# A change to a kernel

A Trainium2 kernel in raw Bass. Each change is traced through the code before it is run; then its result is given, and at the end why.

## The inputs

From the reference program:

~~~python
D_MODEL = 1024
BATCH = 1
SEQ = 1024
DEPTH = 2
CHUNK = 64
N_MIXERS = 2
EPS = 1e-6
A_HEADS = 16
A_HEAD_DIM = 64
A_Q_RANK = 256
A_KV_RANK = 128
IDX_HEADS = 8
IDX_DIM = 64
TOPK_MAX = 256
Q_BLOCK = 128
A_PROJ = A_Q_RANK + A_KV_RANK + IDX_DIM + IDX_HEADS
B_HEAD = 64
B_HEADS = D_MODEL // B_HEAD
DECAY_RANK = 64
AAA_RANK = 64
GATE_RANK = 128
GN_EPS = 64e-5
D_FF = 2816
CONV_W = 3
N_A = (DEPTH + 1) // 2
N_B = DEPTH // 2
kernel_name = 'hybrid_dsa_rwkv7_convffn_adaln'
_drawn_inputs = setup_inputs
def setup_inputs(seed: int = 0) -> dict:
    key = jax.random.key(seed)
    ks = iter(jax.random.split(key, 48))
    f32 = jnp.float32
    D = D_MODEL
    H, dh, C = A_HEADS, A_HEAD_DIM, A_KV_RANK
    def nrm(shape, scale):
        return jax.random.normal(next(ks), shape, f32) * scale
    def gain(shape):
        return 1.0 + nrm(shape, 0.05)
    return {
        'x': nrm((BATCH, SEQ, D), 1.0),
        'c': nrm((BATCH, D), 1.0),
        'ada_w': nrm((DEPTH, D, 6 * D), 0.5 * D ** -0.5),
        'ada_b': nrm((DEPTH, 6 * D), 0.02),
        'norm_mix': gain((DEPTH, D)),
        'norm_ffn': gain((DEPTH, D)),
        'norm_final': gain((D,)),
        'a_w_in': nrm((N_A, D, A_PROJ), D ** -0.5),
        'a_q_norm': gain((N_A, A_Q_RANK)),
        'a_kv_norm': gain((N_A, C)),
        'a_kidx_g': gain((N_A, IDX_DIM)),
        'a_kidx_b': nrm((N_A, IDX_DIM), 0.02),
        'a_w_uq': nrm((N_A, A_Q_RANK, H * dh), A_Q_RANK ** -0.5),
        'a_w_qi': nrm((N_A, A_Q_RANK, IDX_HEADS * IDX_DIM), A_Q_RANK ** -0.5),
        'a_w_uk': nrm((N_A, H, C, dh), C ** -0.5),
        'a_w_uv': nrm((N_A, H, C, dh), C ** -0.5),
        'a_w_o': nrm((N_A, H * dh, D), (H * dh) ** -0.5),
        'b_mu': jax.random.uniform(next(ks), (N_B, 6, D), f32),
        'b_w_r': nrm((N_B, D, D), D ** -0.5),
        'b_w_k': nrm((N_B, D, D), D ** -0.5),
        'b_w_v': nrm((N_B, D, D), D ** -0.5),
        'b_w_o': nrm((N_B, D, D), D ** -0.5),
        'b_w0': nrm((N_B, D), 0.5),
        'b_w1': nrm((N_B, D, DECAY_RANK), D ** -0.5),
        'b_w2': nrm((N_B, DECAY_RANK, D), 0.5 * DECAY_RANK ** -0.5),
        'b_a0': nrm((N_B, D), 0.1),
        'b_a1': nrm((N_B, D, AAA_RANK), D ** -0.5),
        'b_a2': nrm((N_B, AAA_RANK, D), 0.5 * AAA_RANK ** -0.5),
        'b_g1': nrm((N_B, D, GATE_RANK), D ** -0.5),
        'b_g2': nrm((N_B, GATE_RANK, D), GATE_RANK ** -0.5),
        'b_k_k': 0.85 + nrm((N_B, D), 0.05),
        'b_k_a': gain((N_B, D)),
        'b_r_k': nrm((N_B, B_HEADS, B_HEAD), 0.1),
        'b_gn_g': gain((N_B, D)),
        'b_gn_b': nrm((N_B, D), 0.02),
        'f_w_up': nrm((DEPTH, D, 2 * D_FF), D ** -0.5),
        'f_conv_w': nrm((DEPTH, CONV_W, 2 * D_FF), 0.6),
        'f_conv_b': nrm((DEPTH, 2 * D_FF), 0.02),
        'f_w_down': nrm((DEPTH, D_FF, D), D_FF ** -0.5),
    }
def setup_inputs(seed=0):
    import zlib
    import numpy as np
    out = dict(_drawn_inputs(seed))
    spreads = {}
    factors = {'a_q_norm': 2.908,
     'a_kv_norm': 6.264,
     'a_kidx_b': 5.265,
     'b_w1': 4.368,
     'b_w2': 4.084,
     'b_a0': 5.909,
     'b_k_k': 200.0,
     'b_k_a': 5.175,
     'b_gn_g': 27.645,
     'b_gn_b': 38.073,
     'f_conv_b': 6.689,
     'norm_ffn': 4.375}
    for name, (base, spread) in spreads.items():
        noise = np.random.default_rng([zlib.crc32(name.encode()), seed]).standard_normal(out[name].shape)
        drawn = base * np.exp(spread * noise) if base else spread * noise
        out[name] = __import__('jax').numpy.asarray(drawn.astype(out[name].dtype))
    for name, factor in factors.items():
        out[name] = (out[name] * factor).astype(out[name].dtype)
    return out
~~~

## The kernel

This version passes the check below. Parts that the changes do not touch are left out, as marked.

~~~python
from collections import namedtuple
from contextlib import ExitStack
import concourse.bass as bass
from concourse import mybir
F32 = mybir.dt.float32
F32R = mybir.dt.float32r
U8 = mybir.dt.uint8
ACT = mybir.ActivationFunctionType
ALU = mybir.AluOpType
AX_X = mybir.AxisListType.X
P = 128
S = 1024
D = 1024
KT = D // P
TT = S // P
HALF = 512
NH = S // HALF
CHUNK = 64
EPS = 1e-6
GN_EPS = 64e-5
A_HEADS, A_DH = 16, 64
Q_RANK, KV_RANK = 256, 128
IDX_HEADS, IDX_DIM = 8, 64
TOPK = 256
A_PROJ = Q_RANK + KV_RANK + IDX_DIM + IDX_HEADS
D_FF = 2816
FT = D_FF // P
CONV_W = 3
FF_TILES = 2
PARTS = FT // FF_TILES
UNSELECTED = 1e30
INADMISSIBLE = -2e38
TAKEN = -3e38
PARAM_ROWS = [
# ... lines 35 to 42 left out
def param_columns():
    col, at, rows = {}, 0, []
    for tile in PARAM_ROWS:
        here = 0
        for name, n in tile:
            col[name] = at + here
            here += n
        rows.append((at, here))
        at += here
    return col, rows, at
PCOL, PTILES, NPCOL = param_columns()
class Kern:
    pass
def alloc(k, stack):
    nc = k.nc
    k.sb = lambda name, shape, dt=F32: stack.enter_context(nc.sbuf_tensor(name, shape, dt))
    k.sem = lambda name: stack.enter_context(nc.semaphore(name))
# ... lines 60 to 66 left out
    k.ps = [stack.enter_context(nc.psum_tensor(f"ps{i}", [P, S], F32)) for i in range(4)]
# ... lines 68 to 74 left out
    k.w_used = k.sem("w_used")
    k.stage_done = k.sem("stage_done")
    k.stages = 0
    k.blocks = 0
    k.landed = [0, 0]
    k.parts = {"pe": [], "act": [], "dve": [], "pool": [], "sp": []}
# ... lines 81 to 83 left out
def mod_col(layer, which, t=0):
    return layer * 48 + which * KT + t
def stage_end(k):
    k.stages += 1
    n = 3 * k.stages
    for name in ("pe", "act", "dve"):
        def barrier(eng, n=n):
            eng.drain().then_inc(k.stage_done, 1)
            eng.wait_ge(k.stage_done, n)
        k.parts[name].append(barrier)
    return n
def passes3(pe, out, w_hi, w_lo, x_hi, x_lo, first, last):
    pe.matmul(out, w_hi, x_hi, start=first, stop=False)
    pe.matmul(out, w_hi, x_lo, start=False, stop=False)
    return pe.matmul(out, w_lo, x_hi, start=False, stop=last)
def split_block(k, pool, s, kts, b):
    for n, tiles in enumerate((slice(0, kts // 2), slice(kts // 2, kts))):
        raw, hi = k.w_raw[s][:, tiles, :], k.w_hi[s][:, tiles, :]
        one = k.ones[:, 0:1].unsqueeze(2).to_broadcast([P, kts // 2, P])
        pool.tensor_tensor(hi, raw, one, ALU.mult).then_inc(k.w_hi_done, 1)
        pool.wait_ge(k.w_hi_done, b * 2 + (n + 1))
        pool.tensor_tensor(k.w_lo[s][:, tiles, :], raw, hi.bitcast(F32), ALU.subtract
                           ).then_inc(k.w_split if n else k.w_half, 1)
def stream_loop(k, trips, blocks, extra=None):
    b0, landed0, count = k.blocks, list(k.landed), len(blocks)
    def load(sp, i):
        for n, (source, kts) in enumerate(blocks):
            if extra:
                extra(sp, i, n)
            sp.wait_ge(k.w_split, i * count + (b0 + n + 1))
            sp.dma_start(k.w_raw[n % 2][:, 0:kts, :], source(i)).then_inc(k.w_landed[n % 2], 16)
    def split(pool, i):
        for n, (_, kts) in enumerate(blocks):
            s, b = n % 2, i * count + (b0 + n)
            pool.wait_ge(k.w_landed[s], i * (8 * count) + (landed0[s] + 16 * (n // 2) + 16))
            pool.wait_ge(k.w_used, b + 1)
            split_block(k, pool, s, kts, b)
    def sp_part(sp):
        if trips is None:
            load(sp, 0)
        else:
            with sp.Fori(0, trips) as i:
                load(sp, i)
    def pool_part(pool):
        if trips is None:
            split(pool, 0)
        else:
            with pool.Fori(0, trips) as i:
                split(pool, i)
# ... lines 133 to 139 left out
def stream_weights(k, count, source):
    return stream_loop(k, count // 2, [(lambda i, s=s: source(i, s), KT) for s in range(2)])
# ... lines 142 to 147 left out
    def sp_part(sp):
        for n, pieces in enumerate(blocks):
            sp.wait_ge(k.w_split, b0 + n + 1)
            for c0, c1, src in pieces:
                sp.dma_start(k.w_raw[n % 2][:, :, c0:c1], src).then_inc(k.w_landed[n % 2], 16)
    def pool_part(pool):
        for n in range(len(blocks)):
            pool.wait_ge(k.w_landed[n % 2], waits[n])
            pool.wait_ge(k.w_used, b0 + n + 1)
            split_block(k, pool, n % 2, KT, b0 + n)
# ... lines 158 to 162 left out
def block_done(k, eng, b):
    eng.wait_ge(k.w_used, b + 3)
def wait_split(k, pe, b, kt=None, kts=KT):
    if kt == 0:
        pe.wait_ge(k.w_half, b + 1)
    elif kt is None or kt == kts // 2:
        pe.wait_ge(k.w_split, b + 3)
def setup_stage(k, a):
    nc = k.nc
    RING = 8
    sems, owned = ExitStack(), []
    def sem(name):
        owned.append(sems.enter_context(nc.semaphore(name)))
        return owned[-1]
    with ExitStack() as st:
        sb = lambda name, shape, dt=F32: st.enter_context(nc.sbuf_tensor(name, shape, dt))
# ... lines 179 to 241 left out
    def pool_part(pool):
        pool.sem_inc(k.w_split, 2)
        pool.memset(k.ident[:, :], 0.0).then_inc(const_ready, 1)
        pool.memset(k.ones[:, :], 1.0).then_inc(const_ready, 1)
        pool.wait_ge(const_ready, 2)
        pool.affine_select(out=k.ident[:, :], in_=k.ident[:, :], compare_op=ALU.not_equal, fill=1.0, base=0,
                           pattern=[[-1, P]], channel_multiplier=1).then_inc(const_ready, 1)
# ... lines 249 to 274 left out
    def act_part(act):
        act.wait_ge(par_done, 1)
        act.activation(cact[:, :], k.pc[:, PCOL["c"]:PCOL["c"] + KT], ACT.Silu).then_inc(c_act, 1)
        for g in range(0, 2 * KT, 2):
            bank = g % 6
            act.wait_ge(x_t, g + 1)
            act.activation(k.h[:, g // 2, 0:HALF], k.ps[1 + bank // 2][:, (bank % 2) * HALF:(bank % 2 + 1) * HALF],
                           ACT.Copy).then_inc(x_act, 1)
# ... lines 283 to 312 left out
    def clear(dve):
        for s in owned:
            dve.sem_clear(s)
# ... lines 316 to 318 left out
def norm_stage(k, gain, layer=None, which=None, hi=None, lo=None, plain=None, keep=None):
# ... lines 320 to 325 left out
    with ExitStack() as own:
        st = keep or own
        sq = [st.enter_context(k.nc.sbuf_tensor(f"nm_sq{n}_{i}", [P, S], F32)) for i in range(2)]
        t = [st.enter_context(k.nc.sbuf_tensor(f"nm_t{n}_{i}", [P, S], F32)) for i in range(2)]
        small = st.enter_context(k.nc.sbuf_tensor(f"nm_small{n}", [P, 3, TT], F32))
# ... lines 331 to 335 left out
    def shift(kt):
        c = mod_col(layer, which, kt)
        return k.mod[:, c:c + 1]
    def act_part(act):
        for kt in range(KT):
            if kt >= 2:
                act.wait_ge(nm["sum"], 8 * n + kt - 1)
            act.activation(sq[kt % 2][:, :], k.h[:, kt, :], ACT.Square).then_inc(nm["sq"], 1)
        act.wait_ge(nm["ms"], n + 1)
        act.activation(root, ms, ACT.Sqrt).then_inc(nm["root"], 1)
        if modulated:
            for kt in range(KT):
                act.wait_ge(nm["t"], 8 * n + kt + 1)
                out = hi[:, kt, :] if split else plain(kt)
                act.activation(out, t[kt % 2][:, :], ACT.Identity, bias=shift(kt)).then_inc(nm["hi"], 1)
    def pe_part(pe):
        for kt in range(KT):
            pe.wait_ge(nm["sq"], 8 * n + kt + 1)
            for tt in range(TT):
                last = pe.matmul(sums[:, tt:tt + 1], sq[kt % 2][:, tt * P:(tt + 1) * P], k.ones[:, 0:1],
                                 start=(kt == 0 and tt == 0), stop=(kt == KT - 1), skip_group_check=True)
            last.then_inc(nm["sum"], 1)
        pe.wait_ge(nm["rinv"], n + 1)
        for tt in range(TT):
            last = pe.transpose(bcast[:, tt * P:(tt + 1) * P], rinv[:, tt:tt + 1].to_broadcast([P, P]), k.ident[:, :])
        last.then_inc(nm["bcast"], 1)
# ... lines 362 to 374 left out
        def low(kt):
            dve.wait_ge(nm["hi"], hi0 + kt + 1)
            dve.scalar_tensor_tensor(out=lo[:, kt, :], in0=t[kt % 2][:, :], scalar=shift(kt),
                                     in1=hi[:, kt, :].bitcast(F32), op0=ALU.add, op1=ALU.subtract
                                     ).then_inc(nm["lo"], 1)
        for kt in range(KT):
# ... lines 381 to 394 left out
def ffn_stage(k, a, layer):
# ... lines 396 to 400 left out
    with ExitStack() as st:
        sb = lambda name, shape, dt=F32: st.enter_context(nc.sbuf_tensor(f"{name}_{layer}", shape, dt))
# ... lines 403 to 411 left out
    if layer == 0:
        before = 3 * k.stages
        m_landed = [k.sem(f"m_landed{i}") for i in range(4)]
        m_acc = k.sem("m_acc")
# ... lines 416 to 422 left out
    def up_block(i, q, n):
        return w_up[:, :, bass.ds(i * (2 * FF_TILES * P) + (q * FF_TILES * P + (n // 2) * P + (n % 2) * D_FF), P)]
    def down_block(i, q, m):
        if isinstance(i, int):
            r0 = FF_TILES * (2 * i + q)
            return w_down[:, r0:r0 + FF_TILES, m * P:(m + 1) * P]
        return w_down[:, bass.ds(i * (2 * FF_TILES) + q * FF_TILES, FF_TILES), m * P:(m + 1) * P]
    UPS = 2 * FF_TILES
    STEP = UPS + KT
    def load_mod(sp, w, half, n):
        if half or not isinstance(w, int):
            sp.wait_ge(m_acc, w * KT + (4 * half - 4 + n + 1))
        else:
            sp.wait_ge(k.stage_done, before)
        r0 = (4 * half + n) * P
        sp.dma_start(ada_w[n][:, :], a.ada_w[1, r0:r0 + P, bass.ds(w * D, D)]).then_inc(m_landed[n], 16)
    def dve_mod(dve, w, half):
        for n in range(4):
            dve.wait_ge(m_landed[n], w * 32 + (16 * half + 16))
            kt = 4 * half + n
            if kt == 0:
                dve.tensor_scalar(ada_acc[:, :], ada_w[0][:, :], k.cact[:, 0:1], None, ALU.mult).then_inc(m_acc, 1)
            else:
                dve.wait_ge(m_acc, w * KT + kt)
                dve.scalar_tensor_tensor(out=ada_acc[:, :], in0=ada_w[n][:, :], scalar=k.cact[:, kt:kt + 1],
                                         in1=ada_acc[:, :], op0=ALU.mult, op1=ALU.add).then_inc(m_acc, 1)
    def pe_mod(pe, w):
        pe.wait_ge(m_acc, w * KT + KT)
        for m in range(KT):
            last = pe.matmul(k.ps[3][:, m:m + 1], ada_acc[:, m * P:(m + 1) * P], k.ones[:, 0:1], start=True, stop=True)
        last.then_inc(m_ps, 1)
    def dve_mod_end(dve, w):
        dve.wait_ge(m_ps, w + 1)
        dve.tensor_tensor(k.mod[:, bass.ds(w * KT + 48, KT)], k.ps[3][:, 0:KT],
                          k.pc[:, bass.ds(w * KT + (PCOL["ada_b"] + 48), KT)], ALU.add).then_inc(m_done, 1)
    def first_loads(sp, i, n):
        if layer == 0:
            load_mod(sp, 0, 0, n)
    def loads(sp, i, n):
        if layer == 0 and n % STEP in (5, 7, 9, 11):
            load_mod(sp, i + 1, n // STEP, (n % STEP - 5) // 2)
    b0 = stream_loop(k, None, [(lambda i, n=n: up_block(0, 0, n), KT) for n in range(UPS)], first_loads)
    if layer == 0:
        def second_loads(sp):
            for n in range(4):
                load_mod(sp, 0, 1, n)
# ... lines 469 to 509 left out
    def pe_part(pe):
        pe_up(pe, tiles0, outs0, b0, first=True)
        with pe.Fori(0, PARTS // 2) as i:
            for q in range(2):
                T, O = i * (2 * FF_TILES) + (tiles0 + q * FF_TILES), i * (2 * KT) + (outs0 + q * KT)
                b = i * (2 * STEP) + (b1 + q * STEP)
                pe_up(pe, T + FF_TILES, O, b, mod=i if layer == 0 and q == 1 else None)
                pe_down(pe, T, O, b + UPS, q, T + FF_TILES)
        pe_down(pe, tiles0 + FT - FF_TILES, outs0 + (PARTS - 1) * KT, b2, 0)
        if layer == 0:
            pe.wait_ge(f["resid"], outs0 + PARTS * KT + 4)
            pe_mod(pe, 5)
# ... lines 522 to 553 left out
    def dve_down(dve, b):
        for m in range(KT):
            block_done(k, dve, b + m)
            gate = mod_col(layer, 5, m)
            dve.scalar_tensor_tensor(out=k.h[:, m, :], in0=k.ps[m % 4][:, :], scalar=k.mod[:, gate:gate + 1],
                                     in1=k.h[:, m, :], op0=ALU.mult, op1=ALU.add).then_inc(f["resid"], 1)
    def act_part(act):
        if layer == 0:
            act.sem_inc(f["u_lin"], 4)
        act.wait_ge(f["zero"], 2 * layer + 2)
        act_up(act, 0, 0, tiles0, b0, 0)
        with act.Fori(0, PARTS // 2) as i:
            for q in range(2):
                act_up(act, i, q + 1, i * (2 * FF_TILES) + (tiles0 + (q + 1) * FF_TILES),
                       i * (2 * STEP) + (b1 + q * STEP), 1 - q)
# ... lines 569 to 578 left out
                def between():
                    if q == 0:
                        dve_mod(dve, i, 1)
                    else:
                        dve_mod_end(dve, i)
                        dve_mod(dve, i + 1, 0)
# ... lines 585 to 596 left out
def split_tiles(k, name, src, hi, lo, landed=None):
    hi_done, lo_done = k.sem(name + "_hi_done"), k.sem(name + "_lo_done")
    def act_part(act):
        for kt in range(KT):
            if landed:
                act.wait_ge(landed[kt], 16)
            act.activation(hi[:, kt, :], src[:, kt, :], ACT.Copy).then_inc(hi_done, 1)
    def dve_part(dve):
        for kt in range(KT):
            dve.wait_ge(hi_done, kt + 1)
            dve.tensor_tensor(lo[:, kt, :], src[:, kt, :], hi[:, kt, :].bitcast(F32), ALU.subtract
                              ).then_inc(lo_done, 1)
    k.parts["act"].append(act_part)
    k.parts["dve"].append(dve_part)
    return lo_done
def project_residual(k, name, w, x_hi, x_lo, x_ready, gate_col):
    b0 = stream_weights(k, KT, lambda i, s: w[:, :, bass.ds(i * (2 * P) + s * P, P)])
    resid = k.sem(name + "_resid")
    def pe_part(pe):
        with pe.Fori(0, KT // 2) as i:
            for s in range(2):
                pe.wait_ge(resid, i * 2 + (s + 1))
                for kt in range(KT):
                    wait_split(k, pe, i * 2 + (b0 + s), kt)
                    pe.wait_ge(x_ready, kt + 1)
                    for n in range(NH):
                        cols = slice(n * HALF, (n + 1) * HALF)
                        last = passes3(pe, k.ps[s][:, cols], k.w_hi[s][:, kt, :], k.w_lo[s][:, kt, :],
                                       x_hi[:, kt, cols], x_lo[:, kt, cols], kt == 0, kt == KT - 1)
                last.then_inc(k.w_used, 1)
    def dve_part(dve):
        dve.sem_inc(resid, 2)
        with dve.Fori(0, KT // 2) as i:
            for s in range(2):
                block_done(k, dve, i * 2 + (b0 + s))
                hm = k.h[:, bass.ds(i * 2 + s, 1), :]
                dve.scalar_tensor_tensor(out=hm, in0=k.ps[s][:, :].unsqueeze(1),
                                         scalar=k.mod[:, bass.ds(i * 2 + (s + gate_col), 1)], in1=hm,
                                         op0=ALU.mult, op1=ALU.add).then_inc(resid, 1)
    k.parts["pe"].append(pe_part)
    k.parts["dve"].append(dve_part)
def dsa_stage(k, a):
    nc = k.nc
    perm, early, scratch = ExitStack(), ExitStack(), ExitStack()
    sb = lambda st, name, shape, dt=F32: st.enter_context(nc.sbuf_tensor("d_" + name, shape, dt))
    before = 3 * k.stages
    q_lat = sb(perm, "q_lat", [P, 2, S])
    ckv_t = sb(perm, "ckv_t", [P, S])
# ... lines 645 to 686 left out
    sem = {n: sems.enter_context(nc.semaphore("d_" + n)) for n in (
# ... lines 688 to 704 left out
    m_landed = [sems.enter_context(nc.semaphore(f"d_m_landed{i}")) for i in range(4)]
    def slope(h):
        return 2.0 ** (-8.0 * (h + 1) / A_HEADS)
    def keys(s):
        return (s + 1) * P
    EARLY = 5
    INDEXED = range(TOPK // P, TT)
    def sp_part(sp):
        sp.wait_ge(k.stage_done, before)
        for dst, src in ((w_uq[:, :, :], a.a_w_uq[0].rearrange("(t p) n -> p t n", p=P)),
                         (w_qi[:, :, :], a.a_w_qi[0].rearrange("(t p) n -> p t n", p=P)),
# ... lines 716 to 725 left out
    def pe_mod(pe, w):
        pe.wait_ge(sem["m_acc"], KT * (w + 1))
        if w == 0:
            pe.wait_ge(sem["evac"], 1)
        for m in range(KT):
            last = pe.matmul(k.ps[0][:, HALF + KT * w + m:HALF + KT * w + m + 1],
                             ada_acc[w % 2][:, m * P:(m + 1) * P], k.ones[:, 0:1], start=True, stop=True)
        last.then_inc(sem["m_ps"], 1)
# ... lines 734 to 876 left out
    stage_end(k)
    prep_done = 3 * k.stages
    def banks(s, i):
        return k.ps[(i + i // 2 if s + 2 in INDEXED else i) % 2]
    def pe_step(pe, s):
# ... lines 882 to 908 left out
        for i in range(A_HEADS + 4):
            if i < A_HEADS:
                A = 16 * s + i
# ... lines 912 to 933 left out
            if 0 <= i - 3 < A_HEADS:
                A = 16 * s + i - 3
# ... lines 936 to 944 left out
            if 0 <= i - 2 < A_HEADS:
                A = 16 * s + i - 2
# ... lines 947 to 954 left out
            if 0 <= i - 4 < A_HEADS:
                h = i - 4
                A = 16 * s + h
# ... lines 958 to 962 left out
    def act_step(act, s):
# ... lines 964 to 979 left out
        for i in range(A_HEADS + 4):
            if i < A_HEADS:
                A = 16 * s + i
# ... lines 983 to 1002 left out
            if 0 <= i - 2 < A_HEADS:
                A = 16 * s + i - 2
# ... lines 1005 to 1009 left out
            if 0 <= i - 3 < A_HEADS:
                A = 16 * s + i - 3
# ... lines 1012 to 1020 left out
    def dve_step(dve, s):
# ... lines 1022 to 1027 left out
        def search(r):
            if t0 + r:
                dve.wait_ge(sem["take"], t0 + r)
            dve.max(top8[:, :], w1).then_inc(sem["top"], 1)
            dve.wait_ge(sem["top"], t0 + r + 1)
            dve.match_replace(w1, top8[:, :], w1, TAKEN).then_inc(sem["take"], 1)
# ... lines 1034 to 1038 left out
        for i in range(A_HEADS):
            A = 16 * s + i
# ... lines 1041 to 1064 left out
    def finish_dist(dve, s):
        n, d = keys(s), dist[s % 2]
        dve.wait_ge(sem["dist"], s + 1)
        if s in INDEXED:
            w = work[s % 2][:, 0:n]
            dve.wait_ge(sem["take"], (TOPK // 8) * (s + 1 - TOPK // P))
            dve.tensor_scalar(w, w, (INADMISSIBLE + TAKEN) / 2, UNSELECTED, ALU.is_gt, ALU.mult
                              ).then_inc(sem["unsel"], 1)
            dve.wait_ge(sem["unsel"], s + 1 - TOPK // P)
            dve.tensor_tensor(d[:, 0:n], d[:, 0:n], w, ALU.add).then_inc(sem["mask_d"], 1)
        else:
            dve.memset(d[0:CHUNK, n - CHUNK:n], UNSELECTED).then_inc(sem["mask_d"], 1)
    def pool_step(pool, s):
# ... lines 1078 to 1082 left out
        for i in range(A_HEADS):
            A = 16 * s + i
# ... lines 1085 to 1095 left out
    def pool_attention(pool):
        pool.wait_ge(k.stage_done, prep_done)
        pool.iota(dist[0][:, 0:P], [[-1, P]], base=0, channel_multiplier=1,
                  allow_small_or_imprecise_dtypes=True).then_inc(sem["iota"], 1)
        for s in range(TT):
            pool_step(pool, s)
    def act_attention(act):
        act.wait_ge(sem["iota"], 1)
        act.activation(dist[0][:, 0:P], dist[0][:, 0:P], ACT.Abs).then_inc(sem["dist"], 1)
        for s in range(TT):
            act_step(act, s)
    def dve_attention(dve):
        finish_dist(dve, 0)
        for s in range(TT):
            dve_step(dve, s)
    def pe_attention(pe):
        for s in range(TT):
            pe_step(pe, s)
# ... lines 1114 to 1118 left out
    def clear(dve):
        for s in list(sem.values()) + m_landed:
            dve.sem_clear(s)
# ... lines 1122 to 1126 left out
DECAY_C = 0.6065306597126334
PAIRS = KT
R_, K_, V_, W_, A_, G_ = range(6)
def rwkv_project(k, a, scr):
    nc = k.nc
    st = ExitStack()
    sb = lambda name, shape, dt=F32: st.enter_context(nc.sbuf_tensor("rp_" + name, shape, dt))
    sem = {n: k.sem("rp_" + n) for n in ("zero", "omu", "t", "x", "hi", "lo", "hid", "gh_lo", "ev", "w2", "sec")}
    stored = [k.sem(f"rp_stored{i}") for i in range(2)]
    before = 3 * k.stages
    hn = sb("hn", [P, KT, S + 1])
    omu = sb("omu", [P, 48])
# ... lines 1139 to 1148 left out
    def sp_part(sp):
        sp.wait_ge(k.stage_done, before)
        sp.dma_start(wa2[0:64, :], a.b_w2[0]).then_inc(sem["w2"], 16)
        sp.dma_start(wa2[64:P, :], a.b_a2[0]).then_inc(sem["w2"], 16)
# ... lines 1153 to 1158 left out
        big.append(stream_weights(k, KT, lambda i, s, w=w: v(w)[:, :, bass.ds(i * (2 * P) + s * P, P)]))
    mixes = [(1, None), (4, b0), (5, b0 + 1), (0, b0 + 2), (2, big[0] + KT - 1), (3, big[1] + KT - 1)]
    def x_t(act, j, kt):
        n, c = KT * j + kt, mixes[j][0] * 8 + kt
        if n >= 2:
            act.wait_ge(sem["x"], n - 1)
        act.activation(t[n % 2][:, :], hn[:, kt, 1:S + 1], ACT.Copy, scale=omu[:, c:c + 1]).then_inc(sem["t"], 1)
    def x_act(act, j, kt):
        n, prev = KT * j + kt, mixes[j][1]
        act.wait_ge(sem["x"], n + 1)
        if kt == 0 and prev is not None:
            block_done(k, act, prev)
        act.activation(x_hi[:, kt, :], x[n % 2][:, :], ACT.Copy).then_inc(sem["hi"], 1)
        if kt < KT - 2:
            x_t(act, j, kt + 2)
    def x_ahead(act, j):
        for kt in range(2):
            x_t(act, j, kt)
    def x_dve(dve, j):
        def mixed(kt):
            n, c = KT * j + kt, PCOL["b_mu"] + mixes[j][0] * 8 + kt
            dve.wait_ge(sem["t"], n + 1)
            if n >= 2:
                dve.wait_ge(sem["lo"], n - 1)
            dve.scalar_tensor_tensor(out=x[n % 2][:, :], in0=hn[:, kt, 0:S], scalar=k.pc[:, c:c + 1],
                                     in1=t[n % 2][:, :], op0=ALU.mult, op1=ALU.add).then_inc(sem["x"], 1)
        mixed(0)
        mixed(1)
        for kt in range(KT):
# ... lines 1188 to 1193 left out
    def product(pe, out, slot, j, b):
        for kt in range(KT):
            wait_split(k, pe, b, kt)
            pe.wait_ge(sem["lo"], KT * j + kt + 1)
            for n in range(NH):
                cols = slice(n * HALF, (n + 1) * HALF)
                last = passes3(pe, out[:, cols], k.w_hi[slot][:, kt, :], k.w_lo[slot][:, kt, :],
                               x_hi[:, kt, cols], x_lo[:, kt, cols], kt == 0, kt == KT - 1)
        return last
# ... lines 1203 to 1290 left out
    def dve_part(dve):
        dve.memset(hn[:, :, 0:1], 0.0).then_inc(sem["zero"], 1)
        c = PCOL["b_mu"]
        dve.tensor_scalar(omu[:, :], k.pc[:, c:c + 48], -1.0, 1.0, ALU.mult, ALU.add).then_inc(sem["omu"], 1)
        for j in range(3):
            x_dve(dve, j)
        dve.wait_ge(sem["hid"], 4)
        dve.tensor_tensor(g_lo[:, :], t[0][:, :], g_hi[:, :].bitcast(F32), ALU.subtract).then_inc(sem["gh_lo"], 1)
        for j in range(3, 6):
            x_dve(dve, j)
# ... lines 1301 to 1304 left out
def rwkv_stage(k, a):
    nc = k.nc
    scr = nc.dram_tensor("rwkv_scratch", (6, PAIRS, P, S), F32, kind="Internal").ap()
    yscr = nc.dram_tensor("rwkv_y", (PAIRS, P, S), F32, kind="Internal").ap()
    begin = 3 * k.stages
    st = consts = ExitStack()
    sb = lambda name, shape, dt=F32: st.enter_context(nc.sbuf_tensor("rc_" + name, shape, dt))
# ... lines 1312 to 1315 left out
    heads2 = sb("heads2", [P, 2])
    omka = sb("omka", [P, PAIRS])
    mask = sb("mask", [P, 2 * P])
    const, masks = k.sem("rc_const"), k.sem("rc_masks")
    def pool_const(pool):
        pool.wait_ge(k.stage_done, begin)
        n = [0]
        def done(ins):
            n[0] += 1
            ins.then_inc(const, 1)
            pool.wait_ge(const, n[0])
# ... lines 1327 to 1354 left out
    rwkv_project(k, a, scr)
    before = 3 * k.stages
    st = ExitStack()
    BLK = S // P
# ... lines 1359 to 1391 left out
    y_t = st.enter_context(nc.sbuf_tensor("rc_y_t", [P, KT, S], F32))
    y_hi = st.enter_context(nc.sbuf_tensor("rc_y_hi", [P, KT, S], F32R))
    y_lo = st.enter_context(nc.sbuf_tensor("rc_y_lo", [P, KT, S], F32R))
    st.close()
    def bank(i):
        return k.ps[i // 2][:, (i % 2) * HALF:(i % 2 + 1) * HALF]
    sem = {n: k.sem("rc_" + n) for n in (
        "raw", "g", "store", "omka",
        "sq", "scan", "km1", "km", "cump", "sum", "nmax", "nrec", "nroot", "exp", "bc", "kk", "b", "pend", "out",
        "rkw", "bon_ps", "bon",
# ... lines 1402 to 1405 left out
        sem[n] = [k.sem(f"rc_{n}{x}") for x in range(2)]
    v_ld = [k.sem(f"rc_v_ld{i}") for i in range(2)]
    gn_ld = [k.sem(f"rc_gn_ld{i}") for i in range(2)]
    def dve_const(dve):
        c = PCOL["b_k_a"]
        dve.tensor_scalar(omka[:, :], k.pc[:, c:c + PAIRS], -1.0, 1.0, ALU.mult, ALU.add).then_inc(sem["omka"], 1)
    def sp_part(sp):
        sp.wait_ge(k.stage_done, before)
        for p in range(PAIRS):
            if p:
                sp.wait_ge(sem["out"], 7 * p)
# ... lines 1417 to 1426 left out
            if p >= 2:
                store(sp, p - 2)
            if p >= 1:
                sp.dma_start(g_in[:, :], scr[G_, p - 1, :, :]).then_inc(sem["g"], 16)
        store(sp, PAIRS - 2)
        sp.dma_start(g_in[:, :], scr[G_, PAIRS - 1, :, :]).then_inc(sem["g"], 16)
        store(sp, PAIRS - 1)
    def store(sp, p):
        sp.wait_ge(sem["y"], p + 1)
        sp.dma_start(yscr[p, :, :], g_in[:, :]).then_inc(sem["store"], 16)
        sp.wait_ge(sem["store"], 16 * (p + 1))
    def first(q, n=1):
        return isinstance(q, int) and q < n
    def col(name, q):
        return k.pc[:, bass.ds(q + PCOL[name], 1)]
# ... lines 1442 to 1538 left out
    def heads(t):
        return t.rearrange("p (g n) -> p g n", n=64)
    def flat(t):
        return t[:, :, :].rearrange("p b c -> p (b c)")
# ... lines 1543 to 1562 left out
    def post_act(act, q, u, piece):
        if piece == 1:
            act.wait_ge(sem["var"], q + 1)
            act.activation(sm[:, 7, :], sm[:, 6, :], ACT.Sqrt).then_inc(sem["vroot"], 1)
# ... lines 1567 to 1588 left out
    def post_pe(pe, q, u, piece):
        if piece == 3:
            pe.wait_ge(sem["z"], q + 1)
            pe.wait_ge(sem["bon"], min(q + 3, PAIRS) if isinstance(q, int) else q + 3)
            for tt in range(BLK):
                last = pe.transpose(k.ps[3][:, tt * P:(tt + 1) * P], y_n[u][:, tt, :], k.ident[:, :])
            last.then_inc(sem["tp"], 1)
    def hs(h):
        return slice(64 * h, 64 * h + 64)
    LV = range(1, 6)
    def transposes_pe(pe, p, u, g):
        if g == 0:
            pe.wait_ge(v_ld[u], (p - u) * 8 + 16)
            pe.wait_ge(sem["out"], p * 7 + 7)
        for x in range(2):
            blk = 2 * g + x
            toks = slice(blk * P, (blk + 1) * P)
            for i, src in enumerate((ar[u][:, blk, 0, :], b_e[u][:, toks], k_e[u][:, toks], v_t[u][:, toks])):
                last = pe.transpose(bank(x)[:, i * P:(i + 1) * P], src, k.ident[:, :])
            last.then_inc(sem["t_ps"][x], 1)
# ... lines 1609 to 1653 left out
                    pe.wait_ge(sem["x_up"][x], n * 12 + (2 * lv + 1))
                for h in range(2):
                    out = bank(2 + x)[:, h * 2 * P:(h + 1) * 2 * P]
                    last = pe.matmul(out[:, 0:P], xx[x][:, h, 1, :], z[x][:, h, :], start=True, stop=True)
                    if lv < LV[-1]:
                        last = pe.matmul(out[:, P:2 * P], z[x][:, h, :], xx[x][:, h, 1, :], start=True, stop=True)
                last.then_inc(sem["x_ps"][x], 1)
        for x in range(2):
            pe.wait_ge(sem["up_sb"][x], n + 1)
            pe.wait_ge(sem["x_up"][x], n * 12 + 12)
            for h in range(2):
                last = pe.matmul(bank(4 + x)[:, h * P:(h + 1) * P], xx[x][:, h, 0, :], au[x][:, h, :],
                                 start=True, stop=True)
            last.then_inc(sem["wu_ps"][x], 1)
        for x in range(2):
            pe.wait_ge(sem["wu_sb"][x], n + 1)
            for h in range(2):
                last = pe.matmul(bank(4 + x)[hs(h), 0:P], wu[x][:, 0, hs(h)], gm[x][:, h, 1, :], start=True, stop=True)
            last.then_inc(sem["q_ps"][x], 1)
            for c in range(2):
                if x == 0:
                    out = bank(c)
                else:
                    out = bank(3 + c)
                    if c == 1:
                        pe.wait_ge(sem["q_sb"][0], n + 1)
                rows = hs(c)
                pe.matmul(out[:, 0:P], wu[x][rows, 0, :], bk[x][rows, 0, :], start=True, stop=True)
                pe.matmul(out[:, P:2 * P], bk[x][rows, 0, :], wu[x][rows, 1, :], start=True, stop=False,
                          skip_group_check=True)
                pe.matmul(out[:, P:2 * P], bk[x][rows, 1, :], v_n[u][rows, 2 * g + x, :], start=False, stop=True,
                          skip_group_check=True).then_inc(sem["mg_ps"][x], 1)
            if x == 1:
                pe.wait_ge(sem["q_sb"][1], n + 1)
            y = bank(2) if x == 0 else bank(5)
            for h in range(2):
                pe.matmul(y[:, hs(h)], gm[x][:, h, 1, :], wu[x][:, 1, hs(h)], start=h == 0, stop=False,
                          skip_group_check=True)
                pe.matmul(y[:, hs(h)], gm[x][:, h, 3, :], v_n[u][:, 2 * g + x, hs(h)], start=False, stop=False,
                          skip_group_check=True)
        for x in range(2):
            pe.wait_ge(sem["q_sb"][x], n + 1)
            y = bank(2) if x == 0 else bank(5)
            for c in range(2):
                if x == c == 0 and g == 0:
                    pe.wait_ge(sem["zero"], p + 1)
                else:
                    pe.wait_ge(sem["s_new"], n * 4 + (2 * x + c))
                pe.wait_ge(sem["mg_sb"][x], n * 2 + (c + 1))
                out = bank(c if x == 0 else 3 + c)
                pe.matmul(out[:, 0:P], mg[x][c][:, 0, :], state[c][:, :], start=True, stop=True
                          ).then_inc(sem["s_ps"], 1)
                last = pe.matmul(y[hs(c), 0:P], q_t[x][:, hs(c)], state[c][:, :], start=False, stop=c == 1,
                                 skip_group_check=True)
                if x == 1 and c == 0 and following:
                    transposes_pe(pe, *following)
            last.then_inc(sem["y_ps"][x], 1)
    def group_act(act, p, u, g, between):
        n = p * 4 + g
        for x in range(2):
            blk = 2 * g + x
            act.wait_ge(sem["t_ps"][x], n + 1)
            if g or not first(p):
                act.wait_ge(sem["s_ps"], n * 4)
            if g == 0 and not first(p, 2):
                act.wait_ge(sem["tp"], p)
            act.activation(au[x][:, :, 0:64], bank(x)[:, 0:P].rearrange("p (h n) -> p h n", n=64), ACT.Copy
                           ).then_inc(sem["t_sb"][x], 1)
            act.activation(bk[x][:, :, :].rearrange("p i c -> p (i c)"), bank(x)[:, P:3 * P], ACT.Copy
                           ).then_inc(sem["t_sb"][x], 1)
            act.activation(v_n[u][:, blk, :], bank(x)[:, 3 * P:4 * P], ACT.Copy).then_inc(sem["t_sb"][x], 1)
            for h in range(2):
                act.wait_ge(sem["g_ps"][x], n * 4 + (1 + h))
                act.activation(n_t[x][:, h, :], bank(2 + h)[:, 0:P], ACT.Copy).then_inc(sem["n_sb"][x], 1)
        for x in range(2):
            act.wait_ge(sem["up_ps"][x], n + 1)
            act.activation(au[x][:, :, 64:P], bank(4 + x)[:, 0:P].rearrange("p (h n) -> p h n", n=64), ACT.Copy
                           ).then_inc(sem["up_sb"][x], 1)
        for lv in LV:
            for x in range(2):
                act.wait_ge(sem["z_ps"][x], n * 5 + lv)
                act.activation(z[x][:, :, :].rearrange("p h c -> p (h c)"), bank(x)[:, 0:2 * P], ACT.Copy
                               ).then_inc(sem["z_sb"][x], 1)
        for x in range(2):
            act.wait_ge(sem["wu_ps"][x], n + 1)
            act.activation(wu[x][:, :, :].rearrange("p w (h n) -> p w h n", n=64),
                           bank(4 + x)[:, 0:2 * P].rearrange("p (h w n) -> p w h n", h=2, w=2), ACT.Copy
                           ).then_inc(sem["wu_sb"][x], 1)
        between()
        for x in range(2):
            act.wait_ge(sem["y_ps"][x], n + 1)
            act.activation(y_n[u][:, 2 * g + x, :], (bank(2) if x == 0 else bank(5))[:, 0:P], ACT.Copy
                           ).then_inc(sem["y_sb"][x], 1)
    def group_dve(dve, p, u, g, between):
        n = p * 4 + g
        ident4 = k.ident[:, :].unsqueeze(1).to_broadcast([P, 4, P])
        def lmask(lv, part):
            return level[:, lv, part * P:(part + 1) * P].unsqueeze(1).to_broadcast([P, 2, P])
        for x in range(2):
            if g or not first(p):
                dve.wait_ge(sem["s_ps"], n * 4)
            for h in range(2):
                dve.wait_ge(sem["g_ps"][x], n * 4 + (3 + h))
                dve.tensor_tensor(gm[x][:, h, :, :].rearrange("p (j i) c -> p j i c", i=2),
                                  bank(4 + h).rearrange("p (j i c) -> p j i c", i=2, c=P),
                                  upper[:, :, :].unsqueeze(1).to_broadcast([P, 2, 2, P]), ALU.mult).then_inc(sem["g_sb"][x], 1)
            dve.wait_ge(sem["g_sb"][x], n * 2 + 2)
            dve.wait_ge(sem["n_sb"][x], n * 2 + 2)
            dve.tensor_copy(xx[x][:, :, :, :].rearrange("p h i c -> p (h i) c"), ident4).then_inc(sem["x_up"][x], 1)
            dve.wait_ge(sem["x_up"][x], n * 12 + 1)
            dve.sem_inc(sem["seen"], 1)
            dve.copy_predicated(xx[x][:, :, 0, :], lmask(0, 0), gm[x][:, :, 0, :]).then_inc(sem["x_up"][x], 1)
            dve.copy_predicated(xx[x][:, :, 1, :], lmask(0, 1), n_t[x][:, :, :]).then_inc(sem["x_up"][x], 1)
        between()
        for lv in LV:
            for x in range(2):
                dve.wait_ge(sem["x_ps"][x], n * 5 + lv)
                dve.sem_inc(sem["seen"], 1)
                new = bank(2 + x).rearrange("p (h i c) -> p h i c", h=2, i=2)
                for part in range(1 if lv == LV[-1] else 2):
                    dve.copy_predicated(xx[x][:, :, part, :], lmask(lv, part), new[:, :, part, :]
                                        ).then_inc(sem["x_up"][x], 1)
        for x in range(2):
            dve.wait_ge(sem["q_ps"][x], n + 1)
            dve.tensor_tensor(q_t[x][:, :], bank(4 + x)[:, 0:P], ar[u][:, 2 * g + x, 1, :], ALU.add
                              ).then_inc(sem["q_sb"][x], 1)
            for c in range(2):
                dve.wait_ge(sem["mg_ps"][x], n * 2 + (c + 1))
                out = bank(c) if x == 0 else bank(3 + c)
                dve.tensor_tensor(mg[x][c][:, :, :], out[:, 0:2 * P].rearrange("p (i c) -> p i c", c=P),
                                  diag[:, :].unsqueeze(1).to_broadcast([P, 2, P]), ALU.mult).then_inc(sem["mg_sb"][x], 1)
        if g == 0:
            if not first(p):
                dve.wait_ge(sem["s_new"], n * 4)
            dve.memset(state[0][:, :], 0.0).then_inc(sem["zero"], 1)
            dve.wait_ge(sem["zero"], p + 1)
        for x in range(2):
            for c in range(2):
                e = n * 4 + (2 * x + c)
                if not (x == c == 0 and g == 0):
                    dve.wait_ge(sem["s_new"], e)
                dve.wait_ge(sem["mg_sb"][x], n * 2 + (c + 1))
                if x == c == g == 0:
                    dve.wait_ge(sem["pend"], p + 1)
                blk = 2 * g + x
                dve.scalar_tensor_tensor(out=gp[:, :], in0=state[c][:, :], scalar=p_end[u][:, 2 * blk + c:2 * blk + c + 1],
                                         in1=mg[x][c][:, 1, :], op0=ALU.mult, op1=ALU.add).then_inc(sem["gp"], 1)
                dve.wait_ge(sem["gp"], e + 1)
                dve.wait_ge(sem["s_ps"], e + 1)
                dve.tensor_tensor(state[1 - c][:, :], gp[:, :], bank(c if x == 0 else 3 + c)[:, 0:P], ALU.add
                                  ).then_inc(sem["s_new"], 1)
    def pair(eng, p, u, group, prep, post, do_post=True, do_prep=True):
        for g in range(4):
            def between():
                if do_post and post is post_act:
                    post(eng, p - 1, 1 - u, g)
                if do_prep and prep:
                    prep(eng, p + 1, 1 - u, g)
                if do_post and post and post is not post_act:
                    post(eng, p - 1, 1 - u, g)
            if group is group_pe:
                group(eng, p, u, g, between, (p, u, g + 1) if g < 3 else (p + 1, 1 - u, 0) if do_prep else None)
            elif group:
                group(eng, p, u, g, between)
            else:
                between()
    def whole(eng, group, prep, post):
        if prep:
            for piece in range(4):
                prep(eng, 0, 0, piece)
        if group is group_pe:
            transposes_pe(eng, 0, 0, 0)
        pair(eng, 0, 0, group, prep, post, do_post=False)
        with eng.Fori(0, 3) as i:
            pair(eng, i * 2 + 1, 1, group, prep, post)
            pair(eng, i * 2 + 2, 0, group, prep, post)
        pair(eng, PAIRS - 1, 1, group, prep, post, do_prep=False)
        if post:
            for piece in range(4):
                post(eng, PAIRS - 1, 1, piece)
    def pe_all(pe):
        pe.sem_inc(sem["tp"], 1)
        pe.wait_ge(masks, 1)
        whole(pe, group_pe, prep_pe, post_pe)
    def act_all(act):
        whole(act, group_act, prep_act, post_act)
    def dve_all(dve):
        dve.wait_ge(masks, 1)
        dve.wait_ge(sem["omka"], 1)
        whole(dve, group_dve, prep_dve, post_dve)
    def pool_all(pool):
        whole(pool, None, prep_pool, post_pool)
    k.parts["sp"].append(sp_part)
    k.parts["pool"].append(pool_all)
    k.parts["dve"].append(dve_const)
    k.parts["pe"].append(pe_all)
    k.parts["act"].append(act_all)
    k.parts["dve"].append(dve_all)
    stage_end(k)
    y_back = [k.sem(f"rc_y_back{kt}") for kt in range(KT)]
    blocks_done = 3 * k.stages
    def sp_back(sp):
        sp.wait_ge(k.stage_done, blocks_done)
        for kt in range(KT):
            sp.dma_start(y_t[:, kt, :], yscr[kt, :, :]).then_inc(y_back[kt], 16)
    k.parts["sp"].append(sp_back)
    lo_done = split_tiles(k, "rc_y", y_t, y_hi, y_lo, y_back)
    project_residual(k, "rc", a.b_w_o[0].rearrange("(k p) n -> p k n", p=P), y_hi, y_lo, lo_done, mod_col(1, 2))
    stage_end(k)
    consts.close()
def out_stage(k, a):
    nc = k.nc
    with ExitStack() as st:
        y = st.enter_context(nc.sbuf_tensor("y", [P, KT, S], F32))
        row = [st.enter_context(nc.sbuf_tensor(f"out_row{i}", [P, D], F32)) for i in range(2)]
        norm_stage(k, PCOL["norm_final"], plain=lambda kt: y[:, kt, :])
    n = k.norms - 1
    o_t = k.sem("o_t")
    o_copied = k.sem("o_copied")
    o_stored = [k.sem(f"o_stored{i}") for i in range(2)]
    def pe_part(pe):
        pe.wait_ge(k.nm["t"], KT * (n + 1))
        for tt in range(TT):
            if tt >= 2:
                pe.wait_ge(o_copied, tt - 1)
            for kt in range(KT):
                last = pe.transpose(k.ps[2 + tt % 2][:, kt * P:(kt + 1) * P], y[:, kt, tt * P:(tt + 1) * P],
                                    k.ident[:, :])
            last.then_inc(o_t, 1)
    def act_part(act):
        for tt in range(TT):
            act.wait_ge(o_t, tt + 1)
            if tt >= 2:
                act.wait_ge(o_stored[tt % 2], 16 * (tt // 2))
            act.activation(row[tt % 2][:, :], k.ps[2 + tt % 2][:, :], ACT.Copy).then_inc(o_copied, 1)
    def sp_part(sp):
        for tt in range(TT):
            sp.wait_ge(o_copied, tt + 1)
            sp.dma_start(a.out[0, tt * P:(tt + 1) * P, :], row[tt % 2][:, :]).then_inc(o_stored[tt % 2], 16)
        for i in range(2):
            sp.wait_ge(o_stored[i], 16 * (TT // 2))
    for name, part in (("pe", pe_part), ("act", act_part), ("sp", sp_part)):
        k.parts[name].append(part)
def build(nc, a, stages=("dsa", "ffn0", "rwkv", "ffn1")):
    k = Kern()
    k.nc = nc
    with ExitStack() as stack:
        alloc(k, stack)
        setup_stage(k, a)
        if "dsa" in stages:
            dsa_stage(k, a)
        if "ffn0" in stages:
            ffn_stage(k, a, 0)
        if "rwkv" in stages:
            rwkv_stage(k, a)
        if "ffn1" in stages:
            ffn_stage(k, a, 1)
        out_stage(k, a)
        block = stack.enter_context(nc.Block())
        @block.sync
        def _(eng):
            for part in k.parts["sp"]:
                part(eng)
        @block.gpsimd
        def _(eng):
            for part in k.parts["pool"]:
                part(eng)
        @block.tensor
        def _(eng):
            for part in k.parts["pe"]:
                part(eng)
        @block.scalar
        def _(eng):
            for part in k.parts["act"]:
                part(eng)
        @block.vector
        def _(eng):
            for part in k.parts["dve"]:
                part(eng)
_INS = ['x', 'c', 'ada_w', 'ada_b', 'norm_mix', 'norm_ffn', 'norm_final',
        'a_w_in', 'a_q_norm', 'a_kv_norm', 'a_kidx_g', 'a_kidx_b', 'a_w_uq', 'a_w_qi', 'a_w_uk', 'a_w_uv', 'a_w_o',
        'b_mu', 'b_w_r', 'b_w_k', 'b_w_v', 'b_w_o', 'b_w0', 'b_w1', 'b_w2', 'b_a0', 'b_a1', 'b_a2', 'b_g1', 'b_g2',
        'b_k_k', 'b_k_a', 'b_r_k', 'b_gn_g', 'b_gn_b', 'f_w_up', 'f_conv_w', 'f_conv_b', 'f_w_down']
Args = namedtuple("Args", _INS + ["out"])
def kernel(**inputs):
    import numpy as _np
    import concourse.bacc as _bacc
    from concourse import mybir as _mybir
    from concourse.bass_utils import run_bass_kernel_spmd as _run
    nc = _bacc.Bacc("TRN2", target_bir_lowering=False, num_devices=1)
    arrays, views = {}, {}
    for name in _INS:
        v = _np.ascontiguousarray(inputs[name])
        arrays[f"in_{name}_dram"] = v
        views[name] = nc.dram_tensor(f"in_{name}_dram", v.shape, _mybir.dt.from_np(v.dtype), kind="ExternalInput").ap()
    views["out"] = nc.dram_tensor("out_0_dram", (1, S, D), F32, kind="ExternalOutput").ap()
    build(nc, Args(**views))
    r = _run(nc, [arrays], core_ids=[0])
    return r.results[0]["out_0_dram"]
~~~

## The check

Each version is built for the chip and then run in the instruction-level simulator with its race detector on. The run must end, and the outputs must be finite and agree with the reference within bounds. A version can fail by a data race, a semaphore race, a deadlock, NaN or inf, wrong values, a read of memory that it has not written, or a refusal by the build. The simulator fills memory that was never written with NaN and refuses most reads of bytes that still belong to an earlier tile. The race detector takes semaphore waits and drains, with what follows from them, as order. Queue order serves between TensorE's matmuls and transposes, except in the row-tile case below; on another engine it does not order a compute instruction's write after an earlier compute instruction's read, whatever the distance. It also counts as data races, when nothing orders them, two engines on one PSUM bank and 32-partition quadrant, reads included; two matmuls from different row tiles of one tiling mode into one bank and quadrant; and two Pool instructions in which different Q7 cores both read or both write the same 16 partitions, the cores being counted from each operand's start partition. A wait on an engine's compute instruction covers its earlier compute instructions. Most reads of SBUF or PSUM bytes last written under another tensor's name are refused, padding included.

## Change 1, to the kernel above

~~~diff
--- before.py
+++ after.py
@@ -1851,12 +1851,11 @@
     k.parts["dve"].append(dve_all)
     stage_end(k)
     y_back = [k.sem(f"rc_y_back{kt}") for kt in range(KT)]
-    blocks_done = 3 * k.stages
-    def sp_back(sp):
-        sp.wait_ge(k.stage_done, blocks_done)
+    def act_back(act):
+        act.wait_ge(sem["store"], 16 * PAIRS)
         for kt in range(KT):
-            sp.dma_start(y_t[:, kt, :], yscr[kt, :, :]).then_inc(y_back[kt], 16)
-    k.parts["sp"].append(sp_back)
+            act.dma_start(y_t[:, kt, :], yscr[kt, :, :]).then_inc(y_back[kt], 16)
+    k.parts["act"].append(act_back)
     lo_done = split_tiles(k, "rc_y", y_t, y_hi, y_lo, y_back)
     project_residual(k, "rc", a.b_w_o[0].rearrange("(k p) n -> p k n", p=P), y_hi, y_lo, lo_done, mod_col(1, 2))
     stage_end(k)
~~~

### Trace

1. The diff, hunk by hunk.
 - Removed: `blocks_done = 3 * k.stages` and `sp_back`, which held the wait `sp.wait_ge(k.stage_done, blocks_done)` and eight loads `yscr[kt] -> y_t[:, kt, :]` on the SP queue.
 - Added: `act_back`, which waits `sem["store"]` for `16 * PAIRS` and issues the same eight loads from ACT, each adding 16 to `y_back[kt]`. It is appended to `k.parts["act"]` instead of `k.parts["sp"]`.
 - No shape, index, PSUM bank or allocation changes. Touched: SBUF `y_t`, DRAM `yscr`, semaphores `store`, `y_back` and, by removal, `stage_done`.

2. Does `act.wait_ge(sem["store"], 16 * PAIRS)` mean that every store has landed? PAIRS = KT = 8, so it waits for 128. `store(sp, p)` runs in the loop for p = 2..7 with argument 0..5, then with 6 and 7: eight calls at 16 each, 128 in all. After each DMA comes `sp.wait_ge(sem["store"], 16 * (p + 1))`: 16 after the first, 80 after the fifth, 128 after the last. No two stores are in flight on this semaphore, so no mixed partial counts exist, and 128 is reachable only through all eight. The Trainium skill's DMA page says the full increment means the data has landed, and that a dependent DMA must be issued after a wait on it. The read of `yscr` is thus ordered after each write, although it comes from another queue.

3. Is the write to `y_t` ordered after earlier users of its bytes? `y_t` shares space with scratch of the pair loop, whose allocations are partly left out. The removed wait is the concern. `stage_end(k)` runs just before and appends to ACT `eng.drain().then_inc(k.stage_done, 1)` and `eng.wait_ge(k.stage_done, n)` with n = 3 * k.stages, the very value of `blocks_done`. `act_back` is appended later, so ACT has passed that wait before it issues a load. PE, ACT and DVE drains are all behind it, and the ACT datapath itself is drained.

4. SP and Pool are not in that barrier; what about their accesses? The last store reads `g_in`, and its completion is in the 128. SP waited on `sem["y"]` and `sem["out"]` before issuing it, so those waits reach ACT through the store. The previous SP issuer knew the barrier plus these same waits. ACT now knows the barrier plus the store chain: the same set. The bodies of `post_pool` and `prep_pool` are left out, but nothing SP had known is lost to ACT.

5. Can ACT block itself? `act_back` precedes the `act_part` of `split_tiles` in `k.parts["act"]`. It issues eight DMAs, then `act.wait_ge(landed[kt], 16)` for kt = 0, 4, 7 and the others. The DMAs run on the DMA engines, so the wait can be met. The store count depends on SP, whose `sem["y"]` comes from the pair loop, all of it earlier than the barrier on the compute engines; no store depends on anything ACT does after it. No cycle. DVE reads `y_t` after `hi_done`, which ACT raises after the landing wait: ordered.

6. What does SP do now without the barrier wait? Its next part is the weight loading of `project_residual`: `sp.wait_ge(k.w_split, i * count + (b0 + n + 1))`, then a load into `k.w_raw[n % 2]`. These may now land before the barrier, and Pool may split the first two blocks before it as well, since their only link to the barrier was `w_landed`. Could that overwrite live weights? Slot 0 of block b0 is reloaded once `w_split` shows block b0 - 2 split (the count starts at 2 by `pool.sem_inc(k.w_split, 2)`). `w_hi` and `w_lo` are rewritten only after `pool.wait_ge(k.w_used, b + 1)`, the PE release. Those guards do not use `stage_done`.

7. Are the weight buffers aliased by pair-loop scratch? Their allocation lines are left out; they are attributes of `k` used in the dsa, ffn and rwkv stages, and `ffn_stage` layer 1 streams into them with no barrier wait in `first_loads`. The printed pair loop names none of them. Pool's queue also runs `pool_all` before the split.

8. Later SP parts: `ffn_stage` layer 1 shows only weight blocks, and `out_stage` waits `o_copied` before each read. Neither printed part needs `blocks_done`.

9. Legality: ACT is one of the two HWDGE issuers in the Trainium skill's DMA page; this is a plain fp32 DRAM to SBUF copy of 128 partitions without cast. `y_back` semaphores each take one increment of 16 and one waited value. `sem["store"]` is created by `k.sem`, alive to the end, and no printed line clears it.

10. Weighing: the riskiest access is the ACT-issued write to `y_t` over pair-loop scratch, closed by ACT's own `eng.wait_ge(k.stage_done, n)` together with the 128 on `store`. The second risk is the earlier weight prefetch, guarded by `w_split` and `w_used`, with only the hidden allocation left open. The forecast is a pass.

Verdict before the run: it passes the check (chance of passing: 91 in 100).

### Result

The version passed the check.

## Why change 1 passed

A near version failed with a data race:

~~~text
RaceCondition: Single-core race (core 0)
READ(rwkv_y) without proper synchronization with prior op WRITE(rwkv_y) that updates rc_store to 128, but this READ only waited on rc_store >= 112. Both are SDMA packets (numbered per (queue, engine) ring, over the whole run, in the order their producers registered them): prior is packets on HWDGE queue of SP (qSPDynamicHW) engines 0,1,2,3,4,5,6,7,8,9,10,11,12,13,14,15 (#371 on engine 0); current is packets on HWDGE queue of Activation (qActDynamicHW) engines 0,1,2,3,4,5,6,7,8,9,10,11,12,13,14,15 (#55 on engine 0): different DMA queues, and nothing but a waited semaphore orders packets across  [cut]
[cut]
~~~

From that version to this one:

~~~diff
--- before.py
+++ after.py
@@ -1853,4 +1853,5 @@
     y_back = [k.sem(f"rc_y_back{kt}") for kt in range(KT)]
     def act_back(act):
+        act.wait_ge(sem["store"], 16 * PAIRS)
         for kt in range(KT):
             act.dma_start(y_t[:, kt, :], yscr[kt, :, :]).then_inc(y_back[kt], 16)
~~~

The place most easily broken is the read of the last pair's `yscr` row. `store(sp, PAIRS - 1)` issues its DMA after a wait for `sem["y"]`, and SP's wait for that DMA to land is the last thing SP does in that part. No compute engine waits for its landing before the barrier, and SP takes no share in `stage_end`, whose drains come from PE, ACT and DVE alone. ACT's barrier therefore says nothing about the eighth store.

The near version lacks only `act.wait_ge(sem["store"], 16 * PAIRS)`, and its message names exactly that store: a write that "updates rc_store to 128", met by a read that had waited for only 112. The 112 is seven stores of 16. It likely reaches ACT because SP waits for it before loading the last pair's `g_in`, which the final post pieces consume; the waits on `sem["g"]` are left out.

With the line, ACT waits for 8 × 16 = 128. The deciding rule, from the message and also the Trainium skill's DMA page, is that between different DMA queues only a waited completion semaphore orders a dependent DMA. The original was protected by SP's own `sp.wait_ge(sem["store"], 16 * (p + 1))`, at 128, before `sp_back`. ACT's preceding `eng.wait_ge(k.stage_done, n)` keeps the writes to `y_t` behind the compute engines.

On a chip. No chip run of this version is shown, and a pass in the simulator leaves that open.

The trace in hindsight. The forecast was right. Step 2 decided it: eight stores of 16 make 128, each waited for before the next, so the new wait covers all of them. Step 3 rightly found the barrier wait kept on ACT's queue. The trace did not say that the barrier alone leaves the eighth store uncovered; the near run shows it. Steps 4 and 7 rested on left-out lines, `post_pool`, `prep_pool` and the weight allocations; the passing run settles for the checker that the earlier weight loads in step 6 and the writes to `y_t` do not race.

To carry over. When a DMA read-back moves from the queue that issued the stores to another engine, check that the new issuer waits for the full store count, the last store included; a barrier among compute engines does not cover a store that none of them waits for.
